# A change to a kernel

A Trainium2 kernel in raw Bass. Each change is traced through the code before it is run; then its result is given, and at the end why.

## The inputs

From the reference program:

~~~python
D_MODEL = 1024
BATCH = 1
SEQ = 512
DEPTH = 2
GRID_W = 64
CTX_LEN = 256
N_MIXERS = 2
RMS_EPS = 1e-6
RW_HEAD = 64
RW_WIDTH = D_MODEL
RW_HEADS = RW_WIDTH // RW_HEAD
W_LORA = 64
A_LORA = 64
RW_IN_COLS = 4 * RW_WIDTH + 2 * (W_LORA + A_LORA)
RW_MIX_COLS = 3 * RW_WIDTH + 2 * (W_LORA + A_LORA)
GN_EPS = 64e-5
DA_HEADS = 8
DA_HEAD = 64
DA_VHEAD = 2 * DA_HEAD
DA_QW = DA_HEADS * 2 * DA_HEAD
DA_VW = DA_HEADS * DA_VHEAD
DA_GW = DA_VW
DA_IN_COLS = 2 * DA_QW + DA_VW + DA_GW
SUBLN_EPS = 1e-5
ROPE_THETA = 10000.0
ROPE_FREQS = DA_HEAD // 4
Q_BLOCK = 128
N_A = (DEPTH + 1) // 2
N_B = DEPTH // 2
EPS = 1e-6
N_MOD = 9
GROUP_W = 256
MIX_W = 4 * GROUP_W
FNET_HEADS = 4
FNET_HD = GROUP_W // FNET_HEADS
MLA_HEADS = 4
QK_NOPE = 64
QK_ROPE = 32
AXIS_ROPE = QK_ROPE // 2
V_HD = 64
Q_RANK = 192
KV_RANK = 128
ROPE_BASE = 10000.0
SGU_HEADS = 4
SGU_HD = GROUP_W // SGU_HEADS
SGU_CHUNK = 128
POOL_WINDOWS = (2, 4, 8, 16)
POOL_GROUPS = len(POOL_WINDOWS)
D_FF = 2816
OFF_F = 0
def setup_inputs(seed=0):
    out = dict(first_inputs(seed))
    for name, value in second_inputs(seed + 1).items():
        if name != "x":
            out[name + "_2"] = value
    return out
def setup_inputs(seed=0):
    import zlib
    import numpy as np
    out = dict(_drawn_inputs(seed))
    spreads = {}
    factors = {'norm_g': 6.042,
     'rw_w2': 44.588,
     'rw_a0': 7.036,
     'rw_a2': 7.198,
     'rw_gn_g': 64.0,
     'rw_gn_b': 64.0,
     'da_qn': 42.377,
     'da_kn': 49.826,
     'da_lam': 8.0,
     'da_subln': 177.336,
     'ctx_2': 64.0,
     'c_ctx_2': 20.191,
     'g_ffn1_2': 21.368,
     'g_q_2': 200.0,
     'w_uq_2': 10.314,
     'g_kv_2': 200.0,
     'g_sgu_2': 29.208,
     'b_sgu_2': 200.0,
     's_pool_2': 22.52,
     'g_ffn2_2': 22.216,
     'rw_kk': 6.877,
     'b_ada_2': 8.0,
     'w13_ffn1_2': 4.157,
     'w2_ffn1_2': 4.194,
     'g_mix_2': 6.58,
     'w_in_2': 2.972,
     'w_fnet_2': 23.799,
     'w_ukv_2': 3.398,
     'w_sgu_2': 8.0,
     'w_pool_2': 8.0,
     'w_out_2': 2.939,
     'w13_ffn2_2': 4.161,
     'w2_ffn2_2': 4.17}
    for name, (base, spread) in spreads.items():
        noise = np.random.default_rng([zlib.crc32(name.encode()), seed]).standard_normal(out[name].shape)
        drawn = base * np.exp(spread * noise) if base else spread * noise
        out[name] = jnp.asarray(drawn.astype(out[name].dtype))
    for name, factor in factors.items():
        out[name] = (out[name] * factor).astype(out[name].dtype)
    return out
~~~

## The kernel

This version passes the check below. Parts that the changes do not touch are left out, as marked.

~~~python
import math
from contextlib import ExitStack
import concourse.bass as bass
import numpy as np
from concourse import mybir
from concourse.alu_op_type import AluOpType as ALU
F32 = mybir.dt.float32
F32R = mybir.dt.float32r
ACT = mybir.ActivationFunctionType
AX = mybir.AxisListType.X
P = 128
D = 1024
# ... lines 13 to 31 left out
ORDER = (
# ... lines 33 to 37 left out
    row, col = np.arange(P)[:, None], np.arange(P)[None, :]
# ... lines 39 to 41 left out
    def rotation(n, half, start=0):
# ... lines 43 to 55 left out
    row, col = np.arange(P)[:, None] % CH, np.arange(CH)[None, :]
# ... lines 57 to 89 left out
    for name, L in (("dft_lat", LAT), ("dft_ctx", CTX)):
# ... lines 91 to 93 left out
        both = np.stack([np.cos(a) * s, -np.sin(a) * s], 0).reshape(2, L // P, P, L)
# ... lines 95 to 97 left out
        for c0, L in BOTH:
# ... lines 99 to 104 left out
    out, at = {}, 0
# ... lines 106 to 121 left out
SIGNALS = (
# ... lines 123 to 142 left out
    "w_ready0", "w_ready1", "x_ready", "xz_done", "y2_done", "y2_ready", "y_done", "y_ready", "z_done", "z_masked",
)
SHARED = {
# ... lines 146 to 176 left out
    "da_hat_ready": "y_done",
    "da_normed_ready": "y2_done",
# ... lines 179 to 218 left out
        self.name, self.base, self.per = name, 1, 1
    def at(self, i, k):
        return self.per * i + (self.base + k)
# ... lines 222 to 224 left out
    def mark(self, ins, sig=None):
        sig = sig or self.own
        ins.then_inc(sig.h, 1)
        self.count[sig] = self.count.get(sig, 0) + 1
        return sig
    def __call__(self, ins, sig=None):
        sig = self.mark(ins, sig)
        self.eng.wait_ge(sig.h, sig.at(self.i, self.count[sig]))
    def end(self, before={}):
        for sig, n in self.count.items():
# ... lines 235 to 237 left out
    def __init__(self, K, C, at, buf, sum_banks, pair=False):
        self.K, self.C, self.at, self.buf, self.sum_banks, self.pair = K, C, at, [b[:, 0:C] for b in buf], sum_banks, pair
        self.parts = BOTH if C == T else ((0, C // 2), (C // 2, C // 2))
        self.adds = KT - 3 if pair else KT - 2
        sig = K.sig
# ... lines 243 to 279 left out
        at = self.sum_at(p) + t[0]
# ... lines 281 to 291 left out
        mm, PS, ones = self.K.nc.tensor.matmul, self.K.PS, self.K.const("ones")[:, 0:1]
# ... lines 293 to 315 left out
class Kernel:
# ... lines 317 to 329 left out
        self.PS = stack.enter_context(nc.psum_tensor("banks", [P, 8 * PSUM_BANK], F32))
# ... lines 331 to 359 left out
    def sig(self, name, per=1):
        s = self.signals[name]
        s.per = per
        return s
# ... lines 364 to 370 left out
        at, n = self.const_at[name]
        return self.consts[:, at:at + n]
    def par(self, name):
        at, n = PARAM_AT[name]
# ... lines 375 to 378 left out
        out, at = [], 0
# ... lines 380 to 391 left out
        two = lambda k: slice(2 * k, 2 * k + 2)
# ... lines 393 to 406 left out
        bank = lambda b, n=512: PS[:, b * 512:b * 512 + n]
        row_bank, rstd_bank = bank(6, P), 4
        turn_bank = lambda s: bank((3, 7)[s % 2], P)
        mm, tt = nc.tensor.matmul, nc.vector.tensor_tensor
        sig = self.sig
# ... lines 412 to 645 left out
        sig, mm = self.sig, nc.tensor.matmul
# ... lines 647 to 649 left out
        bank = lambda m, c0, n: PS[:, 2 * (m % 4) * 512 + c0:2 * (m % 4) * 512 + c0 + n]
# ... lines 651 to 839 left out
        half = self.small[:, 32:48].rearrange("p (k c) -> p k c", c=2)
        tt, stt, mm = nc.vector.tensor_tensor, nc.vector.scalar_tensor_tensor, nc.tensor.matmul
        bank = lambda b, n=H: PS[:, b * 512:b * 512 + n]
        spans = [(0, C)] if C <= 512 else [(0, H), (H, H)]
        sig = self.sig
# ... lines 845 to 1286 left out
        half = self.small[:, 32:48].rearrange("p (k c) -> p k c", c=2)
        tt, stt, mm = nc.vector.tensor_tensor, nc.vector.scalar_tensor_tensor, nc.tensor.matmul
        bank = lambda b, n=H: PS[:, b * 512:b * 512 + n]
        sig = self.sig
# ... lines 1291 to 1297 left out
        banks, released, release, freed = {}, [-1] * 8, [None] * 8, {}
# ... lines 1299 to 1781 left out
        some, more, lo, h0, h1, wlo = self.overlay("rwkv", [
            ("rw_x_hi", 6 * T, y), ("rw_x_hi2", 2 * T, land), ("rw_x_lo", KT * T, 0), ("rw_w_hi0", KT * P, land + 2 * T),
            ("rw_w_hi1", KT * P, land + 2 * T + KT * P), ("rw_w_lo", 4096, KT * T)])
# ... lines 1785 to 1789 left out
    def rwkv(self):
# ... lines 1791 to 1795 left out
        two = lambda ap: ap.rearrange("p (d n) -> p d n", d=2)
# ... lines 1797 to 1803 left out
        Gs, v, bon = (a[2], a[5]), a[3], (a[4], a[10])
        KR = a[6].rearrange("p (w d n) -> p w d n", w=2, n=T)
        Kt, Rt, kb, bb = KR[:, 0], KR[:, 1], two(a[7]), two(a[8])
        rest, W_, W2, spare = a[9], *self.carve(self.ring, [4096, 256, 6912])
        Wp = W_.rearrange("p (k n) -> p k n", n=512)
        U, past_u = self.carve(self.X, [3 * 772, 3828])
        U = U.rearrange("p (j n) -> p j n", n=772)
        tmp, r, k, kkn, aD, E2, sq = self.carve(rest, [772, T, T, T, 2 * T, 2 * NCH * 65, T])
        sw, Ls = self.carve(spare, [2 * T, 2 * T])
        E3, fac = self.carve(past_u, [2 * T, 2 * T])
        aD, sw, Ls, E3, fac = (two(t) for t in (aD, sw, Ls, E3, fac))
        E2 = E2.rearrange("p (d c n) -> p d c n", d=2, n=65)
        bp = sw[:, 0]
        with_own, without = (E2[:, 0, :, 1:65], E2[:, 1, :, 0:64]), (E2[:, 0, :, 0:64], E2[:, 1, :, 1:65])
        MK0, MK1, XR0, XR1, As0, Vt1 = self.carve(rest, 4 * [1536] + [768, 384])
        GK0, GK1, As1, Mst, Nall = self.carve(spare, 2 * [1536] + [768] + 2 * [1536])
        ZT0, ZT1, Vt0 = self.carve(past_u, 2 * [1536] + [384])
        Mst, Nall = (t.rearrange("p (c b d n) -> p c b d n", c=2, b=NB, d=2) for t in (Mst, Nall))
        MK = [t.rearrange("p (b h d w n) -> p b h d w n", b=3, h=2, d=2, w=2) for t in (MK0, MK1)]
        XR = [t.rearrange("p (b d w h n) -> p b d w h n", b=3, d=2, w=2, h=2) for t in (XR0, XR1)]
        As = [t.rearrange("p (h b d n) -> p h b d n", h=2, b=3, d=2) for t in (As0, As1)]
        GK = [t.rearrange("p (b d h x n) -> p b d h x n", b=3, d=2, h=2, x=2) for t in (GK0, GK1)]
        kbb = [t.rearrange("p (b x h n) -> p b x h n", b=3, x=4, h=2) for t in (ZT0, ZT1)]
        Zs = [t[:, 0:768].rearrange("p (c b d n) -> p c b d n", c=2, b=3, d=2) for t in (ZT0, ZT1)]
        Ts = [t[:, 768:1536].rearrange("p (b d c n) -> p b d c n", b=3, d=2, c=2) for t in (ZT0, ZT1)]
        Vt = [t.rearrange("p (b h n) -> p b h n", b=3, h=2) for t in (Vt0, Vt1)]
        EPc = [self.small[:, 400 + 24 * s:424 + 24 * s].rearrange("p (c b d) -> p c b d", c=2, d=2) for s in range(2)]
        kstd, krec, ostd, orec = (self.small[:, 448 + 12 * s:460 + 12 * s] for s in range(4))
        more = self.small[:, 64:64 + 56].rearrange("p (i n) -> p i n", n=7)
        pair = self.par("pair").rearrange("p (i n) -> p i n", n=12)
        bank = lambda b, n=512: PS[:, b * 512:b * 512 + n]
        banks2 = lambda b: PS[:, b * 512:b * 512 + 1024].rearrange("p (h n) -> p h n", n=512)
        half = lambda x: slice(HD * x, HD * x + HD)
        tok = lambda ch: slice(ch * CH, ch * CH + CH)
        bds = [(b, d) for b in range(3) for d in range(2)]
        tiles = [(x, y) for x in range(2) for y in range(2)]
        sig = self.sig
        w_ready, lw_ready, pads, more_ready = [sig(n, 16) for n in ("pair_w_ready", "pair_w_ready_r", "pair_w_ready_v", "pair_w_ready_g")], sig("lora_w_ready", 16), sig("pads_zeroed"), sig("pair_params_ready")
        proj_done, u_copied, gate_ready = sig("proj_done", 4), sig("u_copied", 3), sig("gate_silu_ready")
        lora_done, rates_ready, fac_ready = sig("lora_done", 4), sig("rates_ready", 4), sig("rate_gains_ready", 2)
        ls_ready, exp_ready = sig("log_decay_ready", 2), sig("exps_ready", 4)
        k_ready, r_ready, v_ready = sig("k_ready"), sig("r_ready"), sig("v_ready")
        ksq_ready, kss_done, kstd_ready = sig("k_square_ready"), sig("k_sum_done"), sig("k_norm_ready")
        krec_ready, kbc_done, kkn_ready = sig("k_rstd_ready"), sig("k_rstd_broadcast", 2), sig("k_normed")
        bsq_ready, bsum_done, streams, bon_ready = sig("bonus_ready"), sig("bonus_sum_done"), sig("streams_ready"), sig("bonus_taken")
        am_done, am_masked = sig("am_done", 24), sig("am_masked", 6)
        as_done, as_ready = sig("as_done", 8), sig("as_ready", 2)
        mk_copied, mk_masked = sig("mk_copied", 6), sig("mk_masked", 6)
        x_ready, z_done, z_masked, xz_done = sig("x_ready", 12), sig("z_done", 40), sig("z_masked", 10), sig("xz_done", 40)
        t_done, t_ready = sig("t_done", 10), sig("t_ready", 10)
# ... lines 1854 to 1860 stand in the diff
        oscan_done, o_ready, osum_done = sig("o_scan_done", 2), sig("o_ready"), sig("o_sum_done")
        o_centred, osq_ready, ovar_done, ostd_ready = sig("o_centred"), sig("o_square_ready"), sig("o_var_done"), sig("o_std_ready")
        orec_ready, obc_done, o_scaled = sig("o_rstd_ready"), sig("o_rstd_broadcast", 2), sig("o_scaled")
        pair_done = sig("pair_done")
        shifted_in, tanh_ready = sig("lora_shifted"), sig("lora_tanh_ready")
        ada_ready, ada_rest = [sig(f"ada_w_ready{s}", 16) for s in range(4)], sig("ada_w_rest", 16)
        rows_done, rows_copied, turned, cols_taken = sig("ada_row_done0", 4), sig("ada_row_copied0"), sig("ada_transposed0"), sig("ada_columns_taken")
        ada_added, back = sig("ada_tile_out0"), sig("residual_loaded", 64)
        w_hi, w_lo, y_stashed, y_back = sig("rw_w_hi", 4), sig("rw_w_lo", 4), sig("y_stashed", 16), sig("y_back", 16)
        ADA = 8
        HK = KT // 2
        in_k = lambda t: t.rearrange("p (k n) -> p k n", n=512)
        ada_at = [in_k(t) for t in (self.HN[:, 0:4096], self.mixer_span(4096, 8192), W_[:, 2048:4096], rest[:, 2048:6144])]
        ada_late = in_k(rest[:, 0:2048])
        ada_tile = lambda n: self.dram["ada_w0"][4 + n] if n < 2 else self.dram["ada_w1"][n - 2]
        ada_w = lambda n, kt: ada_at[n % 4][:, kt] if n % 4 != 2 or kt < HK else ada_late[:, kt - HK]
        sil = self.small[:, 128:128 + 32 * KT].rearrange("p (k n) -> p k n", n=32)
        rows = spare[:, 0:2 * P].rearrange("p (s n) -> p s n", n=P)
        mods = self.mods[:, 32:96].rearrange("p (t c) -> p t c", c=2)
        U_in, tmp_in = self.carve(rest, [3 * 772, 772])
        U_in = U_in.rearrange("p (j n) -> p j n", n=772)
        X3 = self.x3(self.X)
        own = sig("dve_order")
        mm, tt, stt = nc.tensor.matmul, nc.vector.tensor_tensor, nc.vector.scalar_tensor_tensor
        steps = [(s, d) for s in range(1, NCH) for d in range(2)]
        K_, R_, V_, G_ = range(4)
        columns_of = {K_: 1, R_: 0, V_: 2, G_: 3}
        proj_bank = {K_: 6, R_: 4, V_: 6, G_: 4}
        lora_bank = lambda i, q: (2, 4, 2 if i else 0, 4 if i else 2)[q]
        with nc.Block() as block:
            @block.sync
            def _(sp):
                for i in range(PAIRS):
                    for j in range(4 if i else 0):
                        c = columns_of[j] * P
                        sp.wait_ge(proj_done.h, proj_done.at(i - 1, j + 1))
                        sp.dma_start(Wp[:, :, c:c + P], self.dram["rw_pair"][i][:, :, c:c + P]).then_inc(w_ready[j].h, 16)
                    if i:
                        sp.wait_ge(lora_done.h, lora_done.at(i, 0))
                    sp.dma_start(W2, self.dram["rw_lora2"][i]).then_inc(lw_ready.h, 16)
                    if i > 1:
                        sp.wait_ge(pair_done.h, pair_done.at(i - 2, 1))
                        sp.dma_start(stash[:, i - 2], Y[i - 2]).then_inc(y_stashed.h, 16)
                sp.wait_ge(proj_done.h, proj_done.at(PAIRS, 0))
                last, early = PAIRS - 1, slice(0, 3)
                for n in range(2):
                    sp.dma_start(ada_at[n], ada_tile(n)).then_inc(ada_ready[n].h, 16)
                    sp.wait_ge(x_ready.h, x_ready.at(last, 4 * n + 2))
                sp.dma_start(ada_at[2], ada_tile(2)[:, 0:HK]).then_inc(ada_ready[2].h, 16)
                sp.dma_start(X3[:, early, 0:LAT], self.dram["x_t"][:, early]).then_inc(back.h, 16)
# ... lines 1911 to 1949 left out
            def _(pe):
# ... lines 1951 to 2086 left out
                                     src[half(h), d, t], KR[half(h), :, d, t], start=True, stop=True)
                            if q == 3:
                                ins.then_inc(am_done.h, 1)
                def inverse_seed(i, e):
                    for n, (b, d) in enumerate(bds):
                        for h, c in tiles:
                            t = tok(2 * (3 * e + b) + c)
                            ins = mm(bank(4 * e + 2 + h)[half(c), n * CH:n * CH + CH], Kt[half(h), d, t], bb[half(h), d, t],
                                     start=True, stop=True)
                            if n == 5:
                                ins.then_inc(as_done.h, 1)
                def level_z(i, e):
                    for n, (b, d) in enumerate(bds):
                        for c, h in tiles:
                            ins = mm(bank(4 * e + c)[half(h), n * CH:n * CH + CH], As[e][half(c), h, b, d], XR[e][half(c), b, d, 0, h],
                                     start=True, stop=True)
                            if n == 5:
                                ins.then_inc(z_done.h, 1)
                def level_t(i, e):
                    for n, (b, d) in enumerate(bds):
                        ins = nc.tensor.transpose(bank(4 * e + 2, 768)[:, n * P:n * P + P],
                                                  XR[e][:, b, d, 0].rearrange("p h n -> p (h n)"), ident)
                    ins.then_inc(t_done.h, 1)
                def level_xz(i, e):
                    for n, (b, d) in enumerate(bds):
                        for h, c in tiles:
                            ins = mm(bank(4 * e + h)[half(c), n * CH:n * CH + CH], Ts[e][half(h), b, d, c], Zs[e][half(h), c, b, d],
                                     start=True, stop=True)
                            if n == 5:
                                ins.then_inc(xz_done.h, 1)
                def time_major(i, e, b):
                    sl = slice((3 * e + b) * P, (3 * e + b + 1) * P)
                    for n, src in enumerate((Kt[:, 0, sl], Kt[:, 1, sl], v[:, sl])):
                        ins = nc.tensor.transpose(bank(4 * e + 2)[:, n * P:n * P + P], src, ident)
                    ins.then_inc(tr_done.h, 1)
                def time_major_hats(i, e, bs, bnk):
                    for m, b in enumerate(bs):
                        sl = slice((3 * e + b) * P, (3 * e + b + 1) * P)
                        for n, src in enumerate((kb[:, 0, sl], kb[:, 1, sl], bb[:, 0, sl], bb[:, 1, sl])):
                            ins = nc.tensor.transpose(bank(bnk + m)[:, n * P:n * P + P], src, ident)
                    ins.then_inc(hat_done.h, 1)
                def g_products(i, e):
                    for n, (b, d, h) in enumerate((b, d, h) for b, d in bds for h in range(2)):
                        for c in range(2):
                            ins = mm(bank(4 * e + 2, 768)[half(c), n * CH:n * CH + CH], MK[e][half(c), b, h, d, 0], Vt[e][half(c), b, h],
                                     start=True, stop=True)
                            if n == 11:
                                ins.then_inc(g_done.h, 1)
                def y_products(i, e, bs, done):
                    ns = [(b, d, h) for b in bs for d in range(2) for h in range(2)]
# ... lines 2137 to 2143 stand in the diff
                def transitions(i, e):
                    for n, (b, d) in enumerate(bds):
                        for c, h in tiles:
                            mm(bank(4 * e + c)[half(h), n * CH:n * CH + CH], GK[e][half(c), b, d, h, 1], kbb[e][half(c), b, 2 + d, h],
                               start=True, stop=True)
                        for c, h in tiles:
                            mm(bank(4 * e + 2 + c)[half(h), n * CH:n * CH + CH], kbb[e][half(c), b, d, h], Vt[e][half(c), b, h],
                               start=True, stop=False)
                        for c, h in tiles:
                            ins = mm(bank(4 * e + 2 + c)[half(h), n * CH:n * CH + CH], kbb[e][half(c), b, 2 + d, h],
                                     GK[e][half(c), b, d, h, 0], start=False, stop=True)
                            if n == 5:
                                ins.then_inc(mn_done.h, 1)
                def outputs(i):
                    for e in range(2):
                        pe.wait_ge(mk_summed.h, mk_summed.at(i, e + 1))
                        if e:
                            pe.wait_ge(o_copied.h, o_copied.at(i, 1))
                            pe.wait_ge(rt_ready.h, rt_ready.at(i, 1))
                        for b in range(3):
                            for c, h in tiles:
                                mm(bank(2 + c)[half(h), b * CH:b * CH + CH], Vt[e][half(c), b, h], MK[e][half(c), b, h, 0, 1],
                                   start=True, stop=False)
                            for d in range(2):
                                for c, h in tiles:
                                    ins = mm(bank(2 + c)[half(h), b * CH:b * CH + CH], GK[e][half(c), b, d, h, 0], XR[e][half(c), b, d, 1, h],
                                             start=False, stop=d == 1)
                                    if (b, d) == (2, 1):
                                        ins.then_inc(o_done.h, 1)
                            yield 0.35
                        for n, (b, d) in enumerate(bds):
                            for c, h in tiles:
                                ins = mm(bank(4 + c)[half(h), n * CH:n * CH + CH], GK[e][half(c), b, d, h, 1], XR[e][half(c), b, d, 1, h],
                                         start=True, stop=True)
                                if n == 5:
                                    ins.then_inc(o_done.h, 1)
                            yield 0.12
                def blocks_of(i):
                    pe.wait_ge(streams.h, streams.at(i, 1))
                    pe.wait_ge(gate_ready.h, gate_ready.at(i, 1))
                    for j in range(3):
                        for e in range(2):
                            if j:
                                pe.wait_ge(am_masked.h, am_masked.at(i, 2 * (j - 1) + e + 1))
                                pe.wait_ge(mk_copied.h, mk_copied.at(i, 2 * (j - 1) + e + 1))
                            elif e:
                                pe.wait_ge(bon_ready.h, bon_ready.at(i, 1))
                            first_products(i, e, j)
                    for e in range(2):
                        pe.wait_ge(am_masked.h, am_masked.at(i, 4 + e + 1))
                        inverse_seed(i, e)
                    for l in range(5):
                        for e in range(2):
                            if l == 0:
                                pe.wait_ge(as_ready.h, as_ready.at(i, e + 1))
                            pe.wait_ge(x_ready.h, x_ready.at(i, 2 * l + e + 1))
                            level_z(i, e)
                            if 1 <= l <= 3:
                                pe.wait_ge(tm_ready.h, tm_ready.at(i, 2 * (l - 1) + e + 1))
                            if l == 4:
                                pe.wait_ge(g_ready.h, g_ready.at(i, e + 1))
                            level_t(i, e)
                        for e in range(2):
                            pe.wait_ge(z_masked.h, z_masked.at(i, 2 * l + e + 1))
                            pe.wait_ge(t_ready.h, t_ready.at(i, 2 * l + e + 1))
                            level_xz(i, e)
                            if l <= 2:
                                time_major(i, e, l)
                            if l == 3:
                                pe.wait_ge(mk_masked.h, mk_masked.at(i, 5 + e))
                                g_products(i, e)
                            if l == 4:
                                time_major_hats(i, e, (0, 1), 4 * e + 2)
                    for e in range(2):
                        pe.wait_ge(x_ready.h, x_ready.at(i, 10 + e + 1))
                        y_products(i, e, (0, 1), y_done)
                    for e in range(2):
                        pe.wait_ge(hat_ready.h, hat_ready.at(i, e + 1))
# ... lines 2222 to 2229 stand in the diff
                    pe.wait_ge(block_ready.h, block_ready.at(i, 1))
                    owed = -sum(next(fill) for _ in range(3))
                    pe.wait_ge(block_ready.h, block_ready.at(i, 2))
                    for n, (s, d) in enumerate(steps):
                        if n >= 2:
                            pe.wait_ge(state_ready.h, state_ready.at(i, n - 1))
                        to, before = ORDER[d][s], ORDER[d][s - 1]
                        for h in range(2):
                            mm(bank(d)[half(h), 0:CH], Mst[half(h), to % 2, to // 2, d], Nall[half(h), before % 2, before // 2, d],
                               start=True, stop=True).then_inc(scan_done.h, 1)
                        owed += 1.3 if i + 1 < PAIRS else 0.8
                        while d and owed > 0:
                            owed -= next(fill, 3)
                    pe.wait_ge(state_ready.h, state_ready.at(i, 22))
                    for c in range(NCH):
                        ds_ = [d for d in range(2) if ORDER[d][0] != c]
                        for d in ds_:
                            before = ORDER[d][ORDER[d].index(c) - 1]
                            for h in range(2):
                                ins = mm(PS[half(h), CH * c:CH * c + CH], Nall[half(h), before % 2, before // 2, d], Rt[half(h), d, tok(c)],
                                         start=d == ds_[0], stop=d == ds_[-1])
                                if (c, d) == (NCH - 1, ds_[-1]):
                                    ins.then_inc(oscan_done.h, 1)
                    for _ in fill:
                        pass
                def last_norm(gn):
                    tile = lambda n: (*tile_rows(n), *tile_turn(n))
                    pe.wait_ge(o_ready.h, o_ready.at(gn, 1))
                    for _ in head_sum(2, Y[gn], osum_done):
                        pass
                    tile(5)
                    pe.wait_ge(osq_ready.h, osq_ready.at(gn, 1))
                    for _ in head_stats(2, sq, ovar_done):
                        pass
                    tile(6)
                    pe.wait_ge(orec_ready.h, orec_ready.at(gn, 1))
                    for _ in broadcast(2, orec, obc_done):
                        pass
                    tile(7)
                for _ in beside_scan(None, 0, None):
                    pass
                for i in range(PAIRS):
                    blocks_of(i)
                    scan_of(i, beside_scan(i, i + 1, i - 1 if i else None) if i + 1 < PAIRS else beside_last_scan(i))
                last_norm(PAIRS - 1)
            @block.scalar
            def _(act):
                def take_rows(n):
                    act.wait_ge(rows_done.h, rows_done.at(n, 4))
                    if n >= 2:
                        act.wait_ge(turned.h, turned.at(n - 2, 1))
# ... lines 2281 to 2310 left out
                        nc.scalar.activation(fac[:, d], aD[:, d], ACT.Identity, bias=more[:, i, 6:7], scale=pair[:, i, KAW:KAW + 1]).then_inc(fac_ready.h, 1)
                    for d in range(2):
                        act.wait_ge(ls_ready.h, ls_ready.at(i, d + 1))
                        nc.scalar.activation(with_own[d], chunks(Ls[:, d]), ACT.Exp, scale=-DECAY_C).then_inc(exp_ready.h, 1)
                        nc.scalar.activation(E3[:, d], Ls[:, d], ACT.Exp, scale=DECAY_C).then_inc(exp_ready.h, 1)
                    if gn is not None:
                        centred_squares(gn)
                    if gn is not None:
                        deviations(gn)
                    act.wait_ge(k_ready.h, k_ready.at(i, 1))
                    nc.scalar.activation(sq, k, ACT.Square, scale=pair[:, i, KKW:KKW + 1]).then_inc(ksq_ready.h, 1)
                    take_projection(i, R_)
                    head(i, G_)
                    act.wait_ge(kss_done.h, kss_done.at(i, 1))
                    nc.scalar.activation(kstd, bank(6, 12), ACT.Sqrt, bias=eps[:, 3:4]).then_inc(kstd_ready.h, 1)
                    take_projection(i, V_)
                    act.wait_ge(proj_done.h, proj_done.at(i, 4))
                    if gn is not None:
                        act.wait_ge(pair_done.h, pair_done.at(gn, 1))
                    nc.scalar.activation(Gs[i % 2], bank(4, T), ACT.Silu).then_inc(gate_ready.h, 1)
                def blocks_of(i):
                    for j in range(3):
                        for e in range(2):
                            act.wait_ge(am_done.h, am_done.at(i, 4 * (2 * j + e) + 4))
                            nc.scalar.copy(MK[e][:, j].rearrange("p h d w n -> p h (d w n)"), banks2(4 * e)[:, :, 0:256]).then_inc(mk_copied.h, 1)
                    for e in range(2):
                        act.wait_ge(as_done.h, as_done.at(i, 4 * e + 4))
                        nc.scalar.copy(As[e].rearrange("p h b d n -> p h (b d n)"), banks2(4 * e + 2)[:, :, 0:384]).then_inc(as_ready.h, 1)
                    for l in range(5):
                        for e in range(2):
                            act.wait_ge(t_done.h, t_done.at(i, 2 * l + e + 1))
                            nc.scalar.copy(Ts[e].rearrange("p b d c n -> p (b d c n)"), bank(4 * e + 2, 768)).then_inc(t_ready.h, 1)
                        for e in range(2):
                            if l <= 2:
                                act.wait_ge(tr_done.h, tr_done.at(i, 2 * l + e + 1))
                                nc.scalar.copy(GK[e][:, l, :, :, 1].rearrange("p d h n -> p (d h) n"),
                                               bank(4 * e + 2, 2 * P).rearrange("p (x n) -> p x n", n=HD))
                                nc.scalar.copy(Vt[e][:, l].rearrange("p h n -> p (h n)"), bank(4 * e + 2)[:, 2 * P:3 * P]).then_inc(tm_ready.h, 1)
                            if l == 3:
                                act.wait_ge(g_done.h, g_done.at(i, 2 * e + 2))
                                nc.scalar.copy(GK[e][:, :, :, :, 0].rearrange("p b d h n -> p (b d h) n"),
                                               bank(4 * e + 2, 768).rearrange("p (x n) -> p x n", n=HD)).then_inc(g_ready.h, 1)
                        if i + 1 < PAIRS and l in (1, 2):
                            head(i + 1, (K_, R_)[l - 1])
                    def take_hats(e, b, n, bnk, m):
                        src, dst = banks2(bnk) if n == 2 else bank(bnk).unsqueeze(1), kbb[e][:, b:b + n]
                        act.wait_ge(hat_done.h, hat_done.at(i, m))
                        act.wait_ge(xz_done.h, xz_done.at(i, 32 + 4 * e + 4))
                        nc.scalar.copy(dst[:, :, 0:2].rearrange("p b x h n -> p b (x h n)"), src[:, :, 0:2 * P])
                        nc.scalar.mul(dst[:, :, 2:4].rearrange("p b x h n -> p b (x h n)"), src[:, :, 2 * P:4 * P], -1.0).then_inc(hat_ready.h, 1)
                    for e in range(2):
# ... lines 2362 to 2368 stand in the diff
                        if i > 1:
                            act.wait_ge(y_stashed.h, y_stashed.at(i - 2, 16))
                        nc.scalar.copy(Y[i][:, 3 * e * P:3 * (e + 1) * P].rearrange("p (b c n) -> p c b n", c=2, n=CH),
                                       banks2(2)[:, :, 0:192].rearrange("p c (b n) -> p c b n", n=CH)).then_inc(o_copied.h, 1)
                act.wait_ge(pads.h, pads.at(0, 1))
                act.wait_ge(more_ready.h, more_ready.at(0, 1))
                act.wait_ge(shifted_in.h, shifted_in.at(0, 1))
                nc.scalar.activation(LW[:, 0, :], LW[:, 0, :], ACT.Tanh).then_inc(tanh_ready.h, 1)
                streams_of(0, None)
                for i in range(PAIRS):
                    blocks_of(i)
                    if i + 1 < PAIRS:
                        streams_of(i + 1, i - 1 if i else None)
                centred_squares(PAIRS - 2)
                take_rows(0)
                take_columns(0)
                deviations(PAIRS - 2)
                for n in range(1, 5):
                    take_rows(n)
                    take_columns(n)
                centred_squares(PAIRS - 1)
                take_rows(5)
                take_columns(5)
                deviations(PAIRS - 1)
                for n in range(6, ADA):
                    take_rows(n)
                    take_columns(n)
            @block.vector
            def _(dve):
                def derived_params(L):
                    ones = eps[:, 5:6]
                    L.mark(nc.vector.tensor_scalar(more[:, :, 0:1], pair[:, :, MU_K:MU_K + 1], -1.0, 1.0, ALU.mult, ALU.add))
                    L.mark(nc.vector.tensor_scalar(more[:, :, 1:2], pair[:, :, MU_R:MU_R + 1], -1.0, 1.0, ALU.mult, ALU.add))
                    L.mark(nc.vector.tensor_scalar(more[:, :, 2:3], pair[:, :, MU_V:MU_V + 1], -1.0, 1.0, ALU.mult, ALU.add))
                    L.mark(nc.vector.tensor_scalar_mul(more[:, :, 3:4], pair[:, :, MU_K:MU_K + 1], 0.5))
                    L.mark(nc.vector.tensor_scalar_mul(more[:, :, 4:5], pair[:, :, MU_R:MU_R + 1], 0.5))
                    L.mark(nc.vector.tensor_scalar_mul(more[:, :, 5:6], pair[:, :, MU_V:MU_V + 1], 0.5))
                    L(nc.vector.tensor_scalar(more[:, :, 6:7], pair[:, :, KAW:KAW + 1], -1.0, 1.0, ALU.mult, ALU.add), more_ready)
                def shifted(i, j, dst, ready, L):
                    dve.wait_ge(u_copied.h, u_copied.at(i, j + 1))
                    b, keep = proj_bank[j] * 512, more[:, i, j:j + 1]
                    L(tt(tmp[:, 0:770], U[:, j, 0:770], U[:, j, 2:772], ALU.add))
                    L.mark(stt(dst[:, 0:LAT], PS[:, b:b + LAT], keep, tmp[:, 0:LAT], ALU.mult, ALU.add))
                    L(stt(dst[:, LAT:T], PS[:, b + LAT:b + T], keep, tmp[:, LAT + 2:T + 2], ALU.mult, ALU.add), ready)
                def remainder(i, j, half, L):
                    dve.wait_ge(w_hi.h, w_hi.at(i, j + 1))
                    ks, cs = slice(4 * half, 4 * half + 4), slice(columns_of[j] * P, columns_of[j] * P + P)
                    ins = tt(WL[:, ks, cs], Wp[:, ks, cs], WH[j % 2][:, ks].bitcast(F32), ALU.subtract)
                    if half:
                        ins.then_inc(w_lo.h, 1)
                def centre(gn, L):
# ... lines 2420 to 2493 left out
                    dve.wait_ge(kbc_done.h, kbc_done.at(nxt, 2))
                    L(stt(kkn, k, pair[:, nxt, KKW:KKW + 1], bank(2, T), ALU.mult, ALU.mult), kkn_ready)
                    L.mark(tt(chunks(Kt[:, 0]), chunks(kkn), without[0], ALU.mult))
                    yield 38
                    L.mark(tt(chunks(Kt[:, 1]), chunks(kkn), without[1], ALU.mult))
                    L.mark(tt(bb[:, 0], aD[:, 0], kkn, ALU.mult))
                    yield 40
                    L(tt(bb[:, 1], aD[:, 1], kkn, ALU.mult))
                    L.mark(tt(bb[:, 0], bb[:, 0], E3[:, 0], ALU.mult))
                    yield 42
                    L.mark(tt(bb[:, 1], bb[:, 1], E3[:, 1], ALU.mult), streams)
                    yield 44
                    dve.wait_ge(bsum_done.h, bsum_done.at(nxt, 1))
                    L(tt(bon[nxt % 2], bank(6, T), v, ALU.mult), bon_ready)
                    yield 44
                def beside_last_scan(gn, L):
                    yield 2
                    receptance_terms(gn + 1, 0, L)
                    yield 4
                    receptance_terms(gn + 1, 1, L)
                    yield 7
                    centre(gn, L)
                    yield 11
                    rstd(gn, L)
                    yield 18
                    normalise(gn, L)
                    yield 21
                    gated(gn, L)
                def receptances(i, L):
                    for d in range(2):
                        L.mark(tt(chunks(Rt[:, d]), chunks(r), with_own[d], ALU.mult))
                def blocks_of(i, L):
                    heads = lambda m: m.unsqueeze(1).broadcast_to([P, 2, *m.shape[1:]])
                    for j in range(3):
                        for e in range(2):
                            dve.wait_ge(am_done.h, am_done.at(i, 4 * (2 * j + e) + 4))
                            src = banks2(4 * e + 2)
                            L(tt(XR[e][:, j].rearrange("p d w h n -> p h (d w) n"), src[:, :, 0:256].rearrange("p h (x n) -> p h x n", n=CH),
                                 heads(mask_bb), ALU.mult), am_masked)
                            if j == 2:
                                X_ = XR[e].rearrange("p b d w h n -> p (b d) w h n")[:, :, 0]
                                L.mark(tt(X_, X_, eye.unsqueeze(1).unsqueeze(1).broadcast_to([P, 6, 2, CH]), ALU.add), x_ready)
                    for l in range(5):
                        for e in range(2):
                            dve.wait_ge(z_done.h, z_done.at(i, 4 * (2 * l + e) + 4))
                            L.mark(tt(Zs[e].rearrange("p c b d n -> p c b (d n)"), banks2(4 * e)[:, :, 0:384].rearrange("p c (b n) -> p c b n", b=3),
                                      levels[:, l].unsqueeze(1).unsqueeze(1).broadcast_to([P, 2, 3, 2 * CH]), ALU.mult), z_masked)
                            if i + 1 < PAIRS and (l, e) in ((2, 0), (3, 0), (4, 0), (4, 1)):
                                remainder(i + 1, (K_, R_)[l // 4], (l - 2) % 2 if l < 4 else e, L)
                        for e in range(2):
                            dve.wait_ge(xz_done.h, xz_done.at(i, 4 * (2 * l + e) + 4))
# ... lines 2545 to 2552 stand in the diff
                        of = lambda b: banks2(b)[:, :, 0:384].rearrange("p c (x n) -> p c x n", n=CH)
                        L.mark(tt(part(Mst), of(4 * e), eye.unsqueeze(1).unsqueeze(1).broadcast_to([P, 2, 6, CH]), ALU.add))
                        ep = EPc[i % 2][:, :, 3 * e:3 * e + 3].rearrange("p c b d -> p c (b d)").unsqueeze(3).broadcast_to([P, 2, 6, CH])
                        L.mark(tt(part(Nall), of(4 * e + 2), ep, ALU.mult), block_ready)
                def scan_of(i, fill, L):
                    due = next(fill)
                    for n, (s, d) in enumerate(steps):
                        dve.wait_ge(scan_done.h, scan_done.at(i, 2 * n + 2))
                        c, b = ORDER[d][s] % 2, ORDER[d][s] // 2
                        L.mark(stt(Nall[:, c, b, d], bank(d)[:, 0:CH], EPc[i % 2][:, c, b, d:d + 1], Nall[:, c, b, d], ALU.mult, ALU.add), state_ready)
                        while due <= n:
                            due = next(fill, 99)
                    dve.wait_ge(o_copied.h, o_copied.at(i, 2))
                    dve.wait_ge(oscan_done.h, oscan_done.at(i, 2))
                    L(tt(Y[i], Y[i], bank(0, T), ALU.add), o_ready)
                    if i + 1 < PAIRS:
                        receptances(i + 1, L)
                    for _ in fill:
                        pass
                L = Chain(dve, own)
                derived_params(L)
                for j in range(2):
                    self.shift(L, U_in[:, j, :], tmp_in, LW[:, j, :], self.par("lora_mu")[:, j:j + 1])
                L.mark(nc.vector.tensor_copy(tmp_in[:, 0:1], tmp_in[:, 0:1]), shifted_in)
                for due in beside_scan(0, None, L):
                    if due == 28:
                        receptances(0, L)
                for i in range(PAIRS):
                    blocks_of(i, L)
                    scan_of(i, beside_scan(i + 1, i - 1 if i else None, L) if i + 1 < PAIRS else beside_last_scan(i - 1, L), L)
                centre(PAIRS - 1, L)
                rstd(PAIRS - 1, L)
                normalise(PAIRS - 1, L)
                gated(PAIRS - 1, L)
                dve.wait_ge(cols_taken.h, cols_taken.at(ADA - 1, 1))
                L(tt(mods, mods, self.par("ada_b")[:, 16:48].unsqueeze(2).broadcast_to([P, 4 * ADA, 2]), ALU.add), ada_added)
                self.advance(L.count[own], own)
        self.advance(1, pads, more_ready, shifted_in, tanh_ready, ada_added, back)
        self.advance(ADA // 4, *ada_ready, ada_rest)
        self.advance(ADA, rows_done, rows_copied, turned, cols_taken)
        self.advance(1, y_back)
        self.advance(6, y_stashed)
        self.advance(PAIRS, w_hi, w_lo, *w_ready, lw_ready, proj_done, u_copied, gate_ready, lora_done, rates_ready, fac_ready, ls_ready,
                     exp_ready, k_ready, r_ready, v_ready, ksq_ready, kss_done, kstd_ready, krec_ready, kbc_done, kkn_ready,
                     bsq_ready, bsum_done, streams, bon_ready, am_done, am_masked, mk_copied, mk_masked, as_done, as_ready, x_ready, z_done, z_masked, xz_done,
                     t_done, t_ready, tr_done, tm_ready, hat_done, hat_ready, g_done, g_ready, y_done, y_ready, y2_done,
                     y2_ready, mn_done, block_ready, o_done, o_copied, rt_ready, mk_summed, scan_done, state_ready, oscan_done, o_ready,
                     osum_done, o_centred, osq_ready, ovar_done, ostd_ready, orec_ready, obc_done, o_scaled, pair_done)
    def diff_attention(self, gain, shift, scale_by):
        nc, PS = self.nc, self.PS
# ... lines 2603 to 2637 left out
        bank = lambda b, n=512: PS[:, b * 512:b * 512 + n]
# ... lines 2639 to 2645 left out
        half = lambda c: slice(HD * c, HD * c + HD)
        mm, tt, stt = nc.tensor.matmul, nc.vector.tensor_tensor, nc.vector.scalar_tensor_tensor
        sig = self.sig
# ... lines 2649 to 2682 left out
        at, n_rope = self.phase_at["rope_da"]
        with nc.Block() as block:
            @block.sync
            def _(sp):
# ... lines 2687 to 2692 left out
                def ada_weights(n):
                    to, loaded, _ = ada_home(n)
# ... lines 2695 to 2698 left out
                    sp.dma_start(to, self.dram[f"ada2_w{n // 18}"][n % 18]).then_inc(loaded.h, 16)
# ... lines 2700 to 2724 left out
            def _(pe):
# ... lines 2726 to 2858 left out
                def ada_rows(n, before=None, to=ada_bank):
# ... lines 2860 to 2863 left out
                    for kt in range(KT):
                        for g in range(4):
                            ins = mm(to[32 * g:32 * g + 32, :], sil[:, kt, :], w[:, kt, g * P:g * P + P], start=kt == 0, stop=kt == KT - 1)
                            if kt == KT - 1:
                                ins.then_inc(rows_done.h, 1)
                def ada_turn(n, to=ada_bank):
                    pe.wait_ge(rows_copied.h, rows_copied.at(n, 1))
                    nc.tensor.transpose(to, rows[:, n % 2], ident).then_inc(turned.h, 1)
# ... lines 2872 to 2900 left out
                for i in range(HEADS):
# ... lines 2902 to 2915 left out
                    if last:
                        ada_rows(extra[1], to=bank(6, P))
# ... lines 2918 to 2923 left out
                    if last:
                        ada_rows(extra[2], to=bank(6, P))
# ... lines 2926 to 3245 left out
        total, slots, at, done, due = sum(p[2] for p in parts), [], 0, 0.0, 0.0
# ... lines 3247 to 3305 left out
        bank = lambda b, n=512: PS[:, b * 512:b * 512 + n]
        half = lambda c: slice(HD * c, HD * c + HD)
        qs = lambda qt: slice(qt * P, qt * P + P)
        mm, tt, stt = nc.tensor.matmul, nc.vector.tensor_tensor, nc.vector.scalar_tensor_tensor
# ... lines 3310 to 3325 left out
        sig = self.sig
# ... lines 3327 to 3915 left out
        two = w2[:, 20:22].transpose(0, 2, 3, 1, 4).reshape(DEPTH, 1, P, 2048)
# ... lines 3917 to 3970 left out
~~~

## The check

Each version is built for the chip and then run in the instruction-level simulator with its race detector on. The run must end, and the outputs must be finite and agree with the reference within bounds. A version can fail by a data race, a semaphore race, a deadlock, NaN or inf, wrong values, a read of memory that it has not written, or a refusal by the build. The simulator fills memory that was never written with NaN and refuses most reads of bytes that still belong to an earlier tile.

## Change 1, to the kernel above

~~~diff
--- before.py
+++ after.py
@@ -1854,7 +1854,7 @@
         tr_done, tm_ready = sig("tr_done", 6), sig("tm_ready", 6)
         hat_done, hat_ready = sig("hat_done", 4), sig("hat_ready", 4)
         g_done, g_ready = sig("g_done", 4), sig("g_ready", 2)
-        y_done, y_ready, y2_done, y2_ready = sig("y_done", 4), sig("y_ready", 2), sig("y2_done", 4), sig("y2_ready", 2)
+        y_done, y_ready, y2_done, y2_ready = sig("y_done", 4), sig("y_ready", 4), sig("y2_done", 4), sig("y2_ready", 8)
         mn_done, block_ready = sig("mn_done", 8), sig("block_ready", 2)
         o_done, o_copied, rt_ready, mk_summed = sig("o_done", 16), sig("o_copied", 2), sig("rt_ready", 2), sig("mk_summed", 2)
         scan_done, state_ready = sig("scan_done", 44), sig("state_ready", 22)
@@ -2137,7 +2137,7 @@
                     for b, d, h in ns:
                         n = 4 * b + 2 * d + h
                         for c in range(2):
-                            ins = mm(bank(4 * e, 1536)[half(c), n * P:n * P + P], XR[e][half(c), b, d, 0, h],
+                            ins = mm(bank(4 * e, 1536)[half(c ^ h), n * P:n * P + P], XR[e][half(c), b, d, 0, h],
                                      GK[e][half(c), b, d, h].rearrange("p x n -> p (x n)"), start=True, stop=True)
                             if (b, d, h) == ns[-1]:
                                 ins.then_inc(done.h, 1)
@@ -2222,8 +2222,8 @@
                         y_products(i, e, (2,), y2_done)
                         time_major_hats(i, e, (2,), 4 * e + 3)
                     for e in range(2):
-                        pe.wait_ge(y_ready.h, y_ready.at(i, e + 1))
-                        pe.wait_ge(y2_ready.h, y2_ready.at(i, e + 1))
+                        pe.wait_ge(y_ready.h, y_ready.at(i, 2 * e + 2))
+                        pe.wait_ge(y2_ready.h, y2_ready.at(i, 2 + 3 * e + 3))
                         pe.wait_ge(hat_ready.h, hat_ready.at(i, 2 + e + 1))
                         transitions(i, e)
                 def scan_of(i, fill):
@@ -2362,7 +2362,10 @@
                         take_hats(e, 0, 2, 4 * e + 2, e + 1)
                     for e in range(2):
                         act.wait_ge(y_done.h, y_done.at(i, 2 * e + 2))
-                        nc.scalar.copy(GK[e][:, 0:2].rearrange("p b d h x n -> p (b d h x n)"), bank(4 * e, 1024)).then_inc(y_ready.h, 1)
+                        y = bank(4 * e, 1024).rearrange("p (x h n) -> p x h n", h=2, n=P)
+                        to = GK[e][:, 0:2].rearrange("p b d h x n -> p (b d) h (x n)")
+                        nc.scalar.copy(to[:, :, 0], y[:, :, 0]).then_inc(y_ready.h, 1)
+                        nc.scalar.copy(to[half(0), :, 1], y[half(1), :, 1]).then_inc(y_ready.h, 1)
                         take_hats(e, 2, 1, 4 * e + 3, 2 + e + 1)
                     for e in range(2):
                         act.wait_ge(o_done.h, o_done.at(i, 8 * e + 4))
@@ -2545,8 +2548,17 @@
                             X_ = XR[e].rearrange("p b d w h n -> p h (b d) w n")[:, :, :, 0]
                             L.mark(tt(X_, X_, banks2(4 * e)[:, :, 0:384].rearrange("p h (x n) -> p h x n", n=CH), ALU.subtract), x_ready)
                     for e in range(2):
+                        dve.wait_ge(y_done.h, y_done.at(i, 2 * e + 2))
+                        y = bank(4 * e, 1024).rearrange("p (x h n) -> p x h n", h=2, n=P)
+                        to = GK[e][:, 0:2].rearrange("p b d h x n -> p (b d) h (x n)")
+                        L.mark(nc.vector.tensor_copy(to[half(1), :, 1], y[half(0), :, 1]), y2_ready)
+                    for e in range(2):
                         dve.wait_ge(y2_done.h, y2_done.at(i, 2 * e + 2))
-                        L.mark(nc.vector.tensor_copy(GK[e][:, 2].rearrange("p d h x n -> p (d h x n)"), bank(4 * e + 2)), y2_ready)
+                        y = bank(4 * e + 2).rearrange("p (d h n) -> p d h n", h=2, n=P)
+                        to = GK[e][:, 2].rearrange("p d h x n -> p d h (x n)")
+                        L.mark(nc.vector.tensor_copy(to[:, :, 0], y[:, :, 0]), y2_ready)
+                        for c in range(2):
+                            L.mark(nc.vector.tensor_copy(to[half(c), :, 1], y[half(1 - c), :, 1]), y2_ready)
                     for e in range(2):
                         dve.wait_ge(mn_done.h, mn_done.at(i, 4 * e + 4))
                         part = lambda t: t[:, :, 3 * e:3 * e + 3].rearrange("p c b d n -> p c (b d) n")
~~~

### Trace

1. Hunks in order.
- H1: `y_ready` per 2 → 4, `y2_ready` per 2 → 8.
- H2: `y_products` writes PSUM partitions `half(c ^ h)` in place of `half(c)`. The columns `n*P` in `bank(4*e, 1536)` and both operands are unchanged.
- H3: the PE waits before `transitions` become `y_ready.at(i, 2e+2)` and `y2_ready.at(i, 3e+5)`.
- H4: ScalarE's single copy of `bank(4e, 1024)` into `GK[e][:, 0:2]` becomes two copies, each incrementing `y_ready`. The first moves h=0 on all partitions. The second moves h=1 from PSUM `half(1)` to SBUF `half(0)`.
- H5: VectorE gains a wait on `y_done` and a copy of h=1 from PSUM `half(0)` to SBUF `half(1)`, out of `bank(4e, 1024)`. The b=2 copy out of `bank(4e+2)` is split into three copies. All of them mark `y2_ready`.

2. Counts. `y_ready` gets 2 increments per e, 4 per pair, which matches per=4. After e=0 the count is 2 and after e=1 it is 4, and PE waits for 2e+2 = 2 and 4. `y2_ready` gets counts 1 and 2 from the new loop (e=0, e=1), then 3, 4, 5 for e=0 and 6, 7, 8 for e=1. The total is 8, matching per=8. PE waits for 5 (e=0) and 8 (e=1). Each of the two semaphores has one incrementing engine in this block, with increments attached to the copies. The Trainium skill (PSUM — Partial Sum Buffer) states that the ScalarE and VectorE queues are strict FIFO and that an engine-attached increment fires on completion, so each value names one set of finished copies. For a middle pair, i=3, PE waits for `y2_ready` at 24+base+5 and 24+base+8. For the last pair the totals reach 8·PAIRS and 4·PAIRS, which `advance(PAIRS, ...)` presumably applies through `per`; the body of `advance` is left out.

3. Data placement, H2 against H4 and H5. With n = 4b+2d+h, `bank(4e, 1024)` holds n = 0..7 at columns (2b+d)·256 + h·128. The view `p (x h n)` with h=2 and n=P gives x = 2b+d, which matches `(b d)` of `to`. The result for chunk half c sits on partitions `half(c^h)`.
- h=0: it sits on `half(c)`, and `to[:, :, 0] <- y[:, :, 0]` is right.
- h=1, c=0: it sits on `half(1)`, and ScalarE copies `y[half(1)]` to `to[half(0)]`.
- h=1, c=1: it sits on `half(0)`, and VectorE copies `y[half(0)]` to `to[half(1)]`.
- b=2: n = 8..11, columns 1024..1535, which is bank 4e+2. h=0 is copied straight and h=1 as `to[half(c)] <- y[half(1-c)]`.
Every element of GK[e] is written once with the intended value.

4. Do the matmuls of H2 collide on PE? The row tile is still c, taken from the operands' `half(c)`. The column tile is c^h. For n=0, c=0 writes partitions 0–63 and c=1 writes 64–127. For n=1, c=0 writes 64–127 and c=1 writes 0–63, all in bank 4e. The Trainium skill (PSUM — Partial Sum Buffer) warns that two TensorE writes from different row tiles of one tiling mode into one bank × quadrant raise a collision.
- Before the change, row tile 0 always wrote quadrants 0–1 and row tile 1 always wrote quadrants 2–3.
- Now (n=0, c=1) is row tile 1 writing quadrants 2–3 of bank 4e, columns 0–127. The very next matmul (n=1, c=0) is row tile 0 writing quadrants 2–3 of the same bank, columns 128–255.
- No wait stands between them; the only increments come at `ns[-1]`. Matmuls on different row tiles run concurrently, so this is an unguarded pair.
- The unchanged code avoids this: `level_z` picks its bank by the row tile (`4*e + c`), and `g_products` keeps row tile and partition half equal.
The pair occurs on every trip, first in pair 0, e=0, in bank 0.

5. Do ScalarE and VectorE meet in one bank × quadrant? Both wait on the same value, `y_done.at(i, 2e+2)`.
- ScalarE then reads `y[:, :, 0]`: all 128 partitions, columns 0–127 and 256–383 of banks 4e and 4e+1.
- VectorE reads `y[half(0), :, 1]`: partitions 0–63, columns 128–255 and 384–511 of the same two banks.
- Quadrants 0–1 of banks 4e and 4e+1 are thus read by two engines.
- Ordering: ScalarE's prior instructions are `take_hats` (waits on `hat_done` and `xz_done`), and VectorE's are the `x_ready` subtractions. VectorE waits on no `y_ready`, and ScalarE waits on no `y2_ready`. Both are released by the same PE increment.
The same page states that reads against reads collide across engines, disjoint columns included. ScalarE's second copy reads `half(1)` and is clear of VectorE's quadrants, but its first copy is not. This conflict is open for e=0 (banks 0, 1) and e=1 (banks 4, 5) of every pair.

6. SBUF hazards of the new VectorE write to `GK[e][half(1), 0:2, :, 1]`. Its earlier readers are the `y_products` matmuls for b = 0, 1, as the moving operand. The wait on `y_done.at(i, 2e+2)` covers the last two matmuls, and the Trainium skill (TensorE: Matmul & The Clock Gate) states that matmuls end in program order. ScalarE's writes cover h=0, and h=1 on `half(0)`, so the bytes are disjoint. The b=2 products read `GK[:, 2]` only, and the wait on `y2_done` guards its overwrite.

7. Reuse of the banks. `transitions` overwrites banks 4e..4e+3 after `y_ready` reaches 2e+2 and `y2_ready` reaches 3e+5. Count 5 includes counts 1 and 2, so VectorE's new reads of banks 0/1 and 4/5 have finished. Bank 4e+2 is read by VectorE alone, while `take_hats(e, 2, ...)` reads 4e+3.

8. Deadlock. VectorE's new waits on `y_done` need only `x_ready` 11 and 12, which it issues earlier in its own stream. No cycle forms.

9. Legality. The shifted copies move 64 partitions from start 64 to start 0 or the reverse. Each has one fp32 PSUM input, an SBUF output, partitions from dim 0, and two free dims. The matmul outputs start at partition 0 or 64, both permitted column tile positions, and stay inside one bank. The listed start-partition check of the compiler back end covers instructions with two SBUF inputs, which these copies are not. On further limits for partition-shifted copies the Trainium skill does not say.

10. Weighing. Counts, placement and reuse close, and no cycle or unwritten read appears. Two PSUM bank conflicts stay open. The first met is the pair of PE writes from different row tiles into quadrants 2–3 of bank 0 in pair 0 (step 4). Next is the unordered ScalarE and VectorE read of banks 0 and 1, quadrants 0–1 (step 5), which no line orders on any schedule. Both are of one class, so the forecast is a data race by PSUM bank conflict.

Verdict before the run: it fails with a data race (chance of passing: 7 in 100).

### Result

The version failed with a data race.

~~~text
PsumBankConflict: PSUM bank conflict (core 0): PE WRITE(banks) and the earlier PE WRITE(banks) both use PSUM bank 0, partitions 64-95, and nothing orders them: the earlier instruction is PE instruction #1231 and engine PE is only synchronized with PE instructions through #1189. PSUM collision: two Tensor Engine matmuls from different row tiles (stationary operands at SBUF partitions 64 and 0, tiling mode 64x64) write the same PSUM bank quadrant (partitions 64-127 and 64-127) without ordering. The PE array runs different row tiles of one tiling mode concurrently; on trn2 this is NRT error 1004 (PSUM_COLLISION) at 4 or more fp32 columns per matmul and silently wrong sums at 1-2 columns.
Prior Instruction I-2031 :  PE Matmult out=[dt.float32@banks_set+262144:[[4096, 64], [1, 128]]] in=[dt.float32@weight_ring_first_set+725248:[[11264, 64], [1, 128]], dt.float32@arena_first_set+1633792:[[25216, 64], [1, 64]]] start_tensor_calc=True stop_tensor_calc=True tile_size=(64, 64) tile_position=(64, 64) 
Current Instruction I-2032 :  PE Matmult out=[dt.float32@banks_set+262272:[[4096, 64], [1, 128]]] in=[dt.float32@weight_ring_first_set+4480:[[11264, 64], [1, 128]], dt.float32@arena_first_set+20032:[[25216, 64], [1, 64]]] start_tensor_calc=True stop_tensor_calc=True tile_size=(64, 64) tile_position=(0, 64) 
~~~

## Trying a fix

Step 4 found this: I-2031 (row tile 64) and I-2032 (row tile 0) are n=0, c=1 and n=1, c=0 in bank 0, partitions 64-127. Banks must separate h; b=2 needs it too, after draining. This also cures step 5. Increments should cover all four tiles.

~~~diff
--- before.py
+++ after.py
@@ -1855,5 +1855,5 @@
         hat_done, hat_ready = sig("hat_done", 4), sig("hat_ready", 4)
         g_done, g_ready = sig("g_done", 4), sig("g_ready", 2)
-        y_done, y_ready, y2_done, y2_ready = sig("y_done", 4), sig("y_ready", 4), sig("y2_done", 4), sig("y2_ready", 8)
+        y_done, y_ready, y2_done, y2_ready = sig("y_done", 8), sig("y_ready", 4), sig("y2_done", 8), sig("y2_ready", 8)
         mn_done, block_ready = sig("mn_done", 8), sig("block_ready", 2)
         o_done, o_copied, rt_ready, mk_summed = sig("o_done", 16), sig("o_copied", 2), sig("rt_ready", 2), sig("mk_summed", 2)
@@ -2136,9 +2136,9 @@
                     ns = [(b, d, h) for b in bs for d in range(2) for h in range(2)]
                     for b, d, h in ns:
-                        n = 4 * b + 2 * d + h
+                        n = 4 * h + (2 * b + d) % 4
                         for c in range(2):
-                            ins = mm(bank(4 * e, 1536)[half(c ^ h), n * P:n * P + P], XR[e][half(c), b, d, 0, h],
+                            ins = mm(bank(4 * e, 1024)[half(c ^ h), n * P:n * P + P], XR[e][half(c), b, d, 0, h],
                                      GK[e][half(c), b, d, h].rearrange("p x n -> p (x n)"), start=True, stop=True)
-                            if (b, d, h) == ns[-1]:
+                            if (b, d) == ns[-1][:2]:
                                 ins.then_inc(done.h, 1)
                 def transitions(i, e):
@@ -2220,8 +2220,9 @@
                     for e in range(2):
                         pe.wait_ge(hat_ready.h, hat_ready.at(i, e + 1))
+                        pe.wait_ge(y_ready.h, y_ready.at(i, 2 * e + 2))
+                        pe.wait_ge(y2_ready.h, y2_ready.at(i, e + 1))
                         y_products(i, e, (2,), y2_done)
                         time_major_hats(i, e, (2,), 4 * e + 3)
                     for e in range(2):
-                        pe.wait_ge(y_ready.h, y_ready.at(i, 2 * e + 2))
                         pe.wait_ge(y2_ready.h, y2_ready.at(i, 2 + 3 * e + 3))
                         pe.wait_ge(hat_ready.h, hat_ready.at(i, 2 + e + 1))
@@ -2362,6 +2363,6 @@
                         take_hats(e, 0, 2, 4 * e + 2, e + 1)
                     for e in range(2):
-                        act.wait_ge(y_done.h, y_done.at(i, 2 * e + 2))
-                        y = bank(4 * e, 1024).rearrange("p (x h n) -> p x h n", h=2, n=P)
+                        act.wait_ge(y_done.h, y_done.at(i, 4 * e + 4))
+                        y = bank(4 * e, 1024).rearrange("p (h x n) -> p x h n", h=2, n=P)
                         to = GK[e][:, 0:2].rearrange("p b d h x n -> p (b d) h (x n)")
                         nc.scalar.copy(to[:, :, 0], y[:, :, 0]).then_inc(y_ready.h, 1)
@@ -2549,11 +2550,11 @@
                             L.mark(tt(X_, X_, banks2(4 * e)[:, :, 0:384].rearrange("p h (x n) -> p h x n", n=CH), ALU.subtract), x_ready)
                     for e in range(2):
-                        dve.wait_ge(y_done.h, y_done.at(i, 2 * e + 2))
-                        y = bank(4 * e, 1024).rearrange("p (x h n) -> p x h n", h=2, n=P)
+                        dve.wait_ge(y_done.h, y_done.at(i, 4 * e + 4))
+                        y = bank(4 * e, 1024).rearrange("p (h x n) -> p x h n", h=2, n=P)
                         to = GK[e][:, 0:2].rearrange("p b d h x n -> p (b d) h (x n)")
                         L.mark(nc.vector.tensor_copy(to[half(1), :, 1], y[half(0), :, 1]), y2_ready)
                     for e in range(2):
-                        dve.wait_ge(y2_done.h, y2_done.at(i, 2 * e + 2))
-                        y = bank(4 * e + 2).rearrange("p (d h n) -> p d h n", h=2, n=P)
+                        dve.wait_ge(y2_done.h, y2_done.at(i, 4 * e + 4))
+                        y = bank(4 * e, 1024).rearrange("p (h x n) -> p x h n", h=2, n=P)[:, 0:2]
                         to = GK[e][:, 2].rearrange("p d h x n -> p d h (x n)")
                         L.mark(nc.vector.tensor_copy(to[:, :, 0], y[:, :, 0]), y2_ready)
~~~

Bank 4e now takes only h=0 and bank 4e+1 only h=1, so each bank half has one row tile. In the first drains ScalarE and VectorE share only bank 4e+1, on opposite halves. The b=2 products wait for both drains. The new counts are 4 per call and 8 per pair. The earlier waits risk a cycle, but ScalarE reaches e=1 after the e=0 hats, which PE issues before waiting for e=1. A left-out use of the changed counts is the main remaining risk. Chance of passing: 89 in 100.

The patched version passed the check.

The pass confirms that the new layout, counts and waits hold in the simulator; the patched version was not run on a chip. The patch cures the fault and keeps the crossed halves. The b=2 products of each `e` can no longer overlap its first drains, because they now reuse the drained banks. For b=2 in bank 4e+2, a PE wait for the earlier products at each switch of h could also have served; the printed order switches h three times, and an order with h outermost only once. No run here tries this. "Increments should cover all four tiles" is not shown: matmuls finish in issue order, so the last one's increment would do.

## Why change 1 failed

The deciding rule stands in the message and in the Trainium skill (PSUM — Partial Sum Buffer): two row tiles of one tiling mode must not write one bank × quadrant unordered, and disjoint columns do not help. At 128 fp32 columns a chip would raise error 1004 too. In the original kernel `half(c)` on both the operands and the output tied each quadrant of these products to one row tile, so no wait was needed.

The trace in hindsight. Step 4 decided it: it named the reported pair and ranked it first. Step 5's columns are right. Step 2 rested partly on the left-out body of `advance`, and said so. The build accepted the partition-shifted copies, which settles step 9's doubt for the builder. The read conflict of step 5 was never reported, since the check stopped earlier, and the patched version no longer has it: in the first drains ScalarE and VectorE share bank 4e+1 on opposite halves.

To carry over. When a change moves the PSUM partition slice of tiled matmuls, list row tile, tiling mode, bank and quadrant for consecutive matmuls: without a wait or an explicit drain, a bank × quadrant may be written from one row tile only within one tiling mode, whatever the columns. When an evacuation is split between ScalarE and VectorE, check that their bank × quadrant sets are disjoint or ordered.
